# A change to a kernel

A Trainium2 kernel in Tile. Each change is traced through the code before it is run; then its result is given, and at the end why.

## The inputs

From the reference program:

~~~python
D_MODEL = 1024
BATCH = 1
SEQ = 256
DEPTH = 2
N_BRANCH = 4
D_BRANCH = D_MODEL // 2
LRU_BLOCKS = 8
LRU_BLOCK_DIM = D_BRANCH // LRU_BLOCKS
LRU_CONV = 4
LRU_C = 8.0
CONF_CONV = 31
DIFF_HEADS = 4
DIFF_DQK = 64
DIFF_DV = 2 * DIFF_DQK
SPA_HEADS = 4
SPA_DH = D_BRANCH // SPA_HEADS
IDX_HEADS = 8
IDX_DH = 32
TOPK_MAX = 256
ROPE_THETA = 500000.0
ROT_FRACTION_DEN = 4
D_FF = 2816
FFN_CONV = 3
PLE_DIM = 256
Q_BLOCK = 128
RMS_EPS = 1e-6
IN_SIZES = (
    D_BRANCH,
    D_BRANCH,
    2 * D_BRANCH,
    DIFF_HEADS * 2 * DIFF_DQK,
    DIFF_HEADS * 2 * DIFF_DQK,
    DIFF_HEADS * DIFF_DV,
    SPA_HEADS * SPA_DH,
    SPA_DH,
    SPA_DH,
    IDX_HEADS * IDX_DH,
    IDX_DH,
    IDX_HEADS,
)
D_IN = sum(IN_SIZES)
IN_SPLITS = tuple(sum(IN_SIZES[:n]) for n in range(1, len(IN_SIZES)))
kernel_name = "hybrid_gated_branch_decoder"
~~~

The reference program's inputs, by name, type and shape:

~~~text
x: float32 [1, 256, 1024]
p: float32 [2, 1, 256, 256]
norm_mix: float32 [2, 1024]
w_in: float32 [2, 1024, 4648]
w_gate: float32 [2, 4, 1024, 1024]
conv_a_w: float32 [2, 4, 512]
conv_a_b: float32 [2, 512]
lru_w_r: float32 [2, 8, 64, 64]
lru_b_r: float32 [2, 512]
lru_w_i: float32 [2, 8, 64, 64]
lru_b_i: float32 [2, 512]
lru_lambda: float32 [2, 512]
conv_b_w: float32 [2, 31, 512]
conv_b_b: float32 [2, 512]
conv_b_norm: float32 [2, 512]
diff_q_norm: float32 [2, 64]
diff_k_norm: float32 [2, 64]
diff_lq1: float32 [2, 64]
diff_lk1: float32 [2, 64]
diff_lq2: float32 [2, 64]
diff_lk2: float32 [2, 64]
diff_subln: float32 [2, 128]
spa_q_norm: float32 [2, 128]
spa_k_norm: float32 [2, 128]
idx_k_norm: float32 [2, 32]
w_branch: float32 [2, 4, 512, 1024]
w_out: float32 [2, 1024, 1024]
norm_ffn: float32 [2, 1024]
w_up: float32 [2, 1024, 5632]
conv_f_w: float32 [2, 3, 5632]
conv_f_b: float32 [2, 5632]
w_down: float32 [2, 2816, 1024]
ple_gate_norm: float32 [2, 1024]
w_ple_gate: float32 [2, 1024, 1024]
w_ple_in: float32 [2, 256, 1024]
ple_norm: float32 [2, 1024]
~~~

## The kernel

This version passes the check below.

~~~python
import math
from contextlib import ExitStack
import numpy as np
import concourse.bass as bass
import concourse.tile as tile
from concourse import mybir
from concourse._compat import with_exitstack
F32 = mybir.dt.float32
F32R = mybir.dt.float32r
BF16 = mybir.dt.bfloat16
AF = mybir.ActivationFunctionType
ALU = mybir.AluOpType
AX = mybir.AxisListType
PSUM = bass.MemoryType.PSUM
P = 128
L = 2
D = 1024
S = 256
DB = 512
KD = D // P
D_FF = 2816
NG = D_FF // P
EPS = 1e-6
NEG = -1e30
THETA = 500000.0
PIECE = 1024
EARLY = 3
CONVL = True
AFTER = lambda m, l, h: ()
MIX = (0, 3, 2, 1)
MIX_ORDER = (("gate", MIX[0]), ("gate", MIX[1]), ("branch", MIX[0]), ("gate", MIX[2]), ("branch", MIX[1]),
             ("gate", MIX[3]), ("branch", MIX[2]), ("branch", MIX[3]))
EVERY = {0: 5.0, 1: 5.0, 2: 4.0, 3: 3.0, 4: 4.5, 5: 2.8}
_V = {}
_o = 0
for _n, _w in (("norm_mix", 8), ("norm_ffn", 8), ("ple_gate_norm", 8), ("ple_norm", 8), ("conv_a_w", 16),
               ("conv_a_b", 4), ("lru_b_r", 4), ("lru_b_i", 4), ("lru_lambda", 4), ("conv_b_w", 124),
               ("conv_b_b", 4), ("conv_b_norm", 4), ("conv_f_w", 132), ("conv_f_b", 44), ("diff_subln", 1)):
    _V[_n] = (_o, _w)
    _o += _w
NV = _o
_R = {}
_o = 0
for _n, _w in (("diff_q_norm", 64), ("diff_k_norm", 64), ("diff_lq1", 64), ("diff_lk1", 64), ("diff_lq2", 64),
               ("diff_lk2", 64), ("spa_q_norm", 128), ("spa_k_norm", 128), ("idx_k_norm", 32)):
    _R[_n] = (_o, _w)
    _o += _w
NR = _o
_C = {}
_o = 0
for _n, _w in (("ident", 128), ("nc30", 128), ("nc38", 128), ("rope_c", 64), ("rope_s", 128), ("rope_i", 32), ("hmask", 4)):
    _C[_n] = (_o, _w)
    _o += _w
NC = _o
def unit_list():
    u = []
    def tok(key, c0, c1, src="w_in", kt=KD):
        g = PIECE // (c1 - c0)
        u.append((key, src, [(k, g, [(c0, c1)]) for k in range(0, kt, g)]))
    def chan(key, src, c0, kt=KD, g=8):
        u.append((key, src, [(k, min(g, kt - k), [(c0, c0 + P)]) for k in range(0, kt, g)]))
    def bu(n):
        chan(("bv", n), "w_in", 1024 + n * P)
        chan(("bg", n), "w_in", 1536 + n * P)
    u.append((("ple_in", 0), "w_ple_in", [(0, 2, [(0, 512)])]))
    bu(0)
    bu(1)
    tok(("tok", "dq"), 3584, 4096)
    tok(("tok", "dk"), 4096, 4608)
    u.append((("ik", 0), "w_in", [(0, KD, [(4608, 4648), P - 40])]))
    tok(("tok", "cq"), 2048, 2560)
    tok(("tok", "ck"), 2560, 3072)
    tok(("tok", "cv"), 3072, 3584)
    for n in range(8):
        chan(("a", n), "w_in", n * P)
    bu(2)
    bu(3)
    for kind, j in MIX_ORDER:
        for c in (0, 512):
            if kind == "gate":
                tok(("gate", j, c), c, c + 512, ("w_gate", j))
            else:
                tok(("branch", j, c), c, c + 512, ("w_branch", j), 4)
    u.append((("ple_in", 1), "w_ple_in", [(0, 2, [(512, 1024)])]))
    for n in range(8):
        chan(("out", n), "w_out", n * P)
    for g in range(NG):
        chan(("upg", g), "w_up", g * P)
        chan(("upv", g), "w_up", D_FF + g * P)
    for n in range(8):
        chan(("down", n), "w_down", n * P, NG)
    for n in range(8):
        chan(("pg", n), "w_ple_gate", n * P)
    return u
UNITS = unit_list()
NPIECE = sum(len(x[2]) for x in UNITS)
@with_exitstack
def decoder_kernel(ctx: ExitStack, tc: tile.TileContext, w_dram, x_dram, p_dram, vec_dram, row_dram, lru_dram,
                   const_dram, out_dram):
    nc = tc.nc
    A, V, T = nc.scalar, nc.vector, nc.tensor
    cst = ctx.enter_context(tc.tile_pool(name="cst", bufs=1))
    wp = ctx.enter_context(tc.tile_pool(name="wp", bufs=1))
    big = ctx.enter_context(tc.tile_pool(name="big", bufs=1))
    sm = ctx.enter_context(tc.tile_pool(name="sm", bufs=1))
    ps = ctx.enter_context(tc.tile_pool(name="ps", bufs=1, space=PSUM))
    RAW_BUFS, SPLIT_BUFS, LEAD, NBIG = 4, 5, 3, 50
    cnt = [0]
    def nm(s):
        cnt[0] += 1
        return f"{s}_{cnt[0]}"
    def bt(tag="big", bufs=NBIG, dtype=F32):
        return big.tile([P, 2, S], dtype, name=nm("b"), tag=tag, bufs=bufs)
    def st(shape, tag, bufs=1, dtype=F32):
        return sm.tile(shape, dtype, name=nm("s"), tag=tag, bufs=bufs)
    def mmbank():
        return ps.tile([P, 2, S], F32, name=nm("mm"), tag="mm", bufs=4)
    def smbank():
        return ps.tile([P, 4, P], F32, name=nm("sp"), tag="sp", bufs=2)
    def scbank():
        return ps.tile([P, 4, S], F32, name=nm("sc"), tag="sc", bufs=1)
    h = [cst.tile([P, 2, S], F32, name=f"h{i}", tag=f"h{i}") for i in range(4)]
    con = cst.tile([P, NC], F32, name="con", tag="con")
    vec = [cst.tile([P, NV], F32, name=f"vec{l}", tag=f"vec{l}") for l in range(L)]
    nc.scalar.dma_start(vec[0], vec_dram[0])
    ones = cst.tile([P, P], F32, name="ones", tag="ones")
    V.memset(ones, 1.0)
    eps = cst.tile([P, 2], F32, name="eps", tag="eps")
    V.memset(eps[:, 0:1], EPS)
    V.memset(eps[:, 1:2], 4 * EPS)
    def cc(name):
        o, w = _C[name]
        return con[:, o:o + w]
    ident, nc30, nc38, hmask = cc("ident"), cc("nc30"), cc("nc38"), cc("hmask")
    rope_c = cc("rope_c").rearrange("p (b t r) -> p b t r", b=2, t=2)
    rope_s = cc("rope_s").rearrange("p (b t r) -> p b t r", b=2, t=2)
    rope_i = cc("rope_i").rearrange("p (b t r) -> p b t r", b=2, t=2)
    mask_bf = cst.tile([P, 2, P], BF16, name="mask_bf", tag="mask_bf")
    ident_bf, nc30_bf = mask_bf[:, 0, :], mask_bf[:, 1, :]
    stream = []
    pidx = 0
    for l in range(L):
        for key, src, pieces in UNITS:
            for (k0, nk, cols) in pieces:
                n = sum(c if isinstance(c, int) else c[1] - c[0] for c in cols)
                stream.append((pidx, nk, n))
                pidx += 1
    ready = []
    nxt = [0]
    last_lo = [None]
    last_hi = [None]
    last_mm = [None]
    def prep_one():
        if nxt[0] >= len(stream):
            return
        i, nk, n = stream[nxt[0]]
        nxt[0] += 1
        m = nk * n
        raw = wp.tile([P, PIECE], F32, name=nm("raw"), tag="raw", bufs=RAW_BUFS)
        hi = wp.tile([P, PIECE], F32R, name=nm("hi"), tag="hi", bufs=SPLIT_BUFS)
        lo = wp.tile([P, PIECE], F32R, name=nm("lo"), tag="lo", bufs=SPLIT_BUFS)
        nc.sync.dma_start(raw[:, :m], w_dram[i, :, :m])
        last_hi[0] = A.activation(hi[:, :m], raw[:, :m], AF.Copy).ins
        last_lo[0] = V.tensor_tensor(lo[:, :m], raw[:, :m], hi[:, :m].bitcast(F32), op=ALU.subtract).ins
        ready.append((hi[:, :m].rearrange("p (k n) -> p k n", k=nk), lo[:, :m].rearrange("p (k n) -> p k n", k=nk)))
    used = [0]
    def take(npieces):
        while nxt[0] < min(len(stream), used[0] + npieces + LEAD):
            prep_one()
        r = ready[used[0]:used[0] + npieces]
        for q in range(used[0], used[0] + npieces):
            ready[q] = None
        used[0] += npieces
        return r
    def split(dst, src, scale=1.0):
        hi, lo = dst
        if scale == 1.0:
            A.activation(hi, src, AF.Copy)
            V.tensor_tensor(lo, src, hi.bitcast(F32), op=ALU.subtract)
        else:
            A.activation(hi, src, AF.Copy, scale=scale)
            V.scalar_tensor_tensor(lo, src, scale, hi.bitcast(F32), op0=ALU.mult, op1=ALU.subtract)
    def mm3(out, wl, xs, c0, first, last):
        wh, wlo = wl
        nk = len(xs)
        for k in range(nk):
            xh, xl = xs[k]
            a = wh[:, k, c0:c0 + P]
            b = wlo[:, k, c0:c0 + P]
            T.matmul(out, a, xh, start=first and k == 0, stop=False)
            T.matmul(out, a, xl, start=False, stop=False)
            last_mm[0] = T.matmul(out, b, xh, start=False, stop=last and k == nk - 1).ins
    def ktiles(pairs):
        return [(pairs[k // 2][0][:, k % 2, :], pairs[k // 2][1][:, k % 2, :]) for k in range(2 * len(pairs))]
    def chan_unit(bank, j, xs, npieces):
        pcs = take(npieces)
        k = 0
        for i, w in enumerate(pcs):
            nk = w[0].shape[1]
            mm3(bank[:, j, :], w, xs[k:k + nk], 0, i == 0, i == len(pcs) - 1)
            k += nk
    def total(acc):
        V.tensor_tensor(acc[:, 0, :], acc[:, 0, :], acc[:, 1, :], op=ALU.add)
        out = smbank().rearrange("p a b -> p (a b)")[:, :S]
        T.matmul(out, ones, acc[:, 0, :], start=True, stop=True)
        return out
    class Norm:
        def __init__(self, gain):
            self.gain, self.pairs, self.xs = gain, [], []
        def add(self, pair):
            i = len(self.pairs)
            self.pairs.append(pair)
            hi, lo = bt(dtype=F32R), bt(dtype=F32R)
            for j in range(2):
                g = self.gain[:, 2 * i + j:2 * i + j + 1]
                A.activation(hi[:, j, :], pair[:, j, :], AF.Copy, scale=g)
                V.scalar_tensor_tensor(lo[:, j, :], pair[:, j, :], g, hi[:, j, :].bitcast(F32), op0=ALU.mult,
                                       op1=ALU.subtract)
            self.xs.append((hi, lo))
            sq = bt()
            A.activation(sq, pair, AF.Square)
            if i == 0:
                self.acc = sq
            else:
                V.tensor_tensor(self.acc, self.acc, sq, op=ALU.add)
        def finish(self):
            out = total(self.acc)
            self.rs = st([P, S], "rs", 2)
            A.activation(self.rs, out, AF.Sqrt, scale=1.0 / D, bias=eps[:, 0:1])
            V.reciprocal(self.rs, self.rs)
            self.rs2 = self.rs[:, None, :].to_broadcast([P, 2, S])
        def xn(self):
            res = []
            for i, pair in enumerate(self.pairs):
                t = bt()
                for j in range(2):
                    V.scalar_tensor_tensor(t[:, j, :], pair[:, j, :], self.gain[:, 2 * i + j:2 * i + j + 1], self.rs,
                                           op0=ALU.mult, op1=ALU.mult)
                hl = (bt(dtype=F32R), bt(dtype=F32R))
                split(hl, t)
                res.append(hl)
            return res
        def scaled(self, bank):
            t = bt()
            V.tensor_tensor(t, bank, self.rs2, op=ALU.mult)
            return t
    def rope(t, H, W, tab, b):
        rot = W // 4
        half = rot // 2
        q = t[:, :, 0:rot]
        cs = tab[:, b, 0, :][:, None, :].to_broadcast([P, H, rot])
        sn = tab[:, b, 1, :]
        t1 = st([P, P], "rp1", 2)[:, :H * rot].rearrange("p (h r) -> p h r", h=H)
        t2 = st([P, P], "rp2", 2)[:, :H * rot].rearrange("p (h r) -> p h r", h=H)
        V.tensor_tensor(t1, q, cs, op=ALU.mult)
        V.tensor_tensor(t2[:, :, 0:half], q[:, :, half:rot], sn[:, None, 0:half].to_broadcast([P, H, half]), op=ALU.mult)
        V.tensor_tensor(t2[:, :, half:rot], q[:, :, 0:half], sn[:, None, half:rot].to_broadcast([P, H, half]), op=ALU.mult)
        V.tensor_tensor(q, t1, t2, op=ALU.add)
    def load_p(l):
        pT = bt()
        nc.sync.dma_start(pT, p_dram[:, l])
        hl = (bt(dtype=F32R), bt(dtype=F32R))
        split(hl, pT)
        return hl
    for l in range(L):
        vv = vec[l]
        rr = cst.tile([P, NR], F32, name=nm("row"), tag="row")
        lam_init = 0.8 - 0.6 * math.exp(-0.3 * l)
        def vcol(name):
            o, w = _V[name]
            return vv[:, o:o + w]
        def rcol(name):
            o, w = _R[name]
            return rr[:, o:o + w]
        if l == 0:
            ph = load_p(0)
            prep_one()
            for i in range(4):
                nc.sync.dma_start(h[i], x_dram[:, 2 * i:2 * i + 2, :])
            nxt_nrm = Norm(vcol("norm_mix"))
            for i in range(4):
                nxt_nrm.add(h[i])
        pk = [(ph[0][:, k, :], ph[1][:, k, :]) for k in range(2)]
        e = [bt() for _ in range(4)]
        acc = [None]
        def embed(half):
            w = take(1)[0]
            for i in (2 * half, 2 * half + 1):
                bank = mmbank()
                for q in range(2):
                    mm3(bank[:, q, :], w, pk, (2 * (i % 2) + q) * P, True, True)
                sq = bt()
                A.activation(sq, bank, AF.Square)
                if acc[0] is None:
                    acc[0] = sq
                else:
                    V.tensor_tensor(acc[0], acc[0], sq, op=ALU.add)
                for q in range(2):
                    n = 2 * i + q
                    A.activation(e[i][:, q, :], bank[:, q, :], AF.Copy, scale=vcol("ple_norm")[:, n:n + 1])
        embed(0)
        nrm = nxt_nrm
        xsk = ktiles(nrm.xs)
        bbanks = []
        for c in range(2):
            bank = mmbank()
            for j in range(2):
                chan_unit(bank, j, xsk, 1)
                if c == 0 and j == 0:
                    nrm.finish()
            bbanks.append(bank)
        if l == 0:
            nc.sync.dma_start(con, const_dram)
            nc.sync.dma_start(vec[1], vec_dram[1])
        nc.sync.dma_start(rr, row_dram[l:l + 1, :].to_broadcast([P, NR]))
        lw = [bt().rearrange("p a (b c) -> p (a b) c", b=2) for _ in range(2)]
        for i in range(2):
            nc.sync.dma_start(lw[i], lru_dram[l, :, 4 * i:4 * i + 4])
        if l == 0:
            A.activation(ident_bf, ident, AF.Copy)
            A.activation(nc30_bf, nc30, AF.Copy)
        sv = st([P, 44], "sv", 2)
        hbr, hbi, lc2, lc4, b2 = (sv[:, 4 * i:4 * i + 4] for i in range(5))
        z, z2, pz, ee = (sv[:, 20 + 4 * i:24 + 4 * i] for i in range(4))
        dl, neglam, gsub = sv[:, 36:38], sv[:, 38:39], sv[:, 39:40]
        V.tensor_scalar(hbr, vcol("lru_b_r"), 0.5, None, op0=ALU.mult)
        V.tensor_scalar(hbi, vcol("lru_b_i"), 0.5, None, op0=ALU.mult)
        V.tensor_scalar(b2, vcol("conv_b_b"), 2.0, None, op0=ALU.mult)
        V.tensor_scalar(gsub, vcol("diff_subln"), 1.0 - lam_init, None, op0=ALU.mult)
        lam = vcol("lru_lambda")
        A.activation(ee, lam, AF.Abs)
        A.activation(ee, ee, AF.Exp, scale=-1.0)
        V.tensor_scalar(z, ee, 2.0, None, op0=ALU.add)
        V.reciprocal(z, z)
        V.tensor_tensor(z, z, ee, op=ALU.mult)
        V.tensor_tensor(z2, z, z, op=ALU.mult)
        V.tensor_scalar(pz, z2, 1.0 / 17, 1.0 / 15, op0=ALU.mult, op1=ALU.add)
        for d in (13, 11, 9, 7, 5, 3, 1):
            V.tensor_tensor(pz, pz, z2, op=ALU.mult)
            V.tensor_scalar(pz, pz, 1.0 / d, None, op0=ALU.add)
        V.tensor_tensor(pz, pz, z, op=ALU.mult)
        V.tensor_scalar(z2, lam, -1.0, 0.0, op0=ALU.mult, op1=ALU.max)
        V.scalar_tensor_tensor(pz, pz, 2.0, z2, op0=ALU.mult, op1=ALU.add)
        V.tensor_scalar(lc2, pz, -4.0, None, op0=ALU.mult)
        V.tensor_scalar(lc4, pz, -2.0, None, op0=ALU.mult)
        for i, (a, b) in enumerate((("diff_lq1", "diff_lk1"), ("diff_lq2", "diff_lk2"))):
            t = st([P, 64], "lamp", 2)
            V.tensor_tensor(t, rcol(a), rcol(b), op=ALU.mult)
            V.tensor_reduce(dl[:, i:i + 1], t, axis=AX.X, op=ALU.add)
        A.activation(dl, dl, AF.Exp)
        V.tensor_tensor(neglam, dl[:, 1:2], dl[:, 0:1], op=ALU.subtract)
        V.tensor_scalar(neglam, neglam, -lam_init, None, op0=ALU.add)
        hr = sv[:, 40:44]
        tp = smbank()
        for b in range(2):
            T.transpose(tp[:, b, :], nrm.rs[:, b * P:(b + 1) * P], ident)
        A.activation(hr[:, 0:2], tp[:, 0:2, 0], AF.Copy)
        A.activation(hr[:, 2:4], tp[:, 0:2, 0], AF.Copy, scale=0.5)
        def tok_unit(xk, n, npieces):
            pcs = take(npieces)
            outs = []
            outs = [mmbank().rearrange("p a b -> p (a b)")[:, :n] for b in range(2)]
            k = 0
            last = len(xk) - 1
            for wh, wl in pcs:
                for kk in range(wh.shape[1]):
                    for b in range(2):
                        bs = slice(b * P, (b + 1) * P)
                        T.matmul(outs[b], xk[k][0][:, bs], wh[:, kk, :], start=k == 0, stop=False)
                        T.matmul(outs[b], xk[k][0][:, bs], wl[:, kk, :], start=False, stop=False)
                        last_mm[0] = T.matmul(outs[b], xk[k][1][:, bs], wh[:, kk, :], start=False, stop=k == last).ins
                    k += 1
                pump()
            return outs
        raws = {}
        def evac_tok(name):
            outs = tok_unit(xsk, 512, 4)
            ts_ = []
            for b in range(2):
                t = bt().rearrange("p a b -> p (a b)")
                A.activation(t, outs[b], AF.Copy, scale=hr[:, b:b + 1])
                ts_.append(t)
            raws[name] = ts_
        o_pairs = {}
        def side_d():
            dq, dk, ik = raws["dq"], raws["dk"], raws["ik"]
            ms = st([P, 2, 6], "msd", 1)
            for b in range(2):
                for hh in range(4):
                    j = st([P, P], "junk", 2)
                    A.activation(j, dq[b][:, hh * P:(hh + 1) * P], AF.Square, scale=P ** -0.5,
                                 accum_out=ms[:, b, hh:hh + 1])
                j = st([P, P], "junk", 2)
                A.activation(j, dk[b][:, 0:P], AF.Square, scale=P ** -0.5, accum_out=ms[:, b, 4:5])
                j = st([P, P], "junk", 2)
                A.activation(j[:, 0:32], ik[b][:, 0:32], AF.Square, scale=32 ** -0.5, accum_out=ms[:, b, 5:6])
                yield
            A.activation(ms, ms, AF.Sqrt, bias=eps[:, 0:1])
            V.reciprocal(ms, ms)
            yield
            ikZ = st([P, 4, S], "ikZ", 1)
            qT = [bt(), bt()]
            kT = st([P, S], "dkT", 1)
            wi = st([P, 2, 8], "wi", 1)
            for b in range(2):
                bs = slice(b * P, (b + 1) * P)
                V.scalar_tensor_tensor(ik[b][:, 0:32], ik[b][:, 0:32], ms[:, b, 5:6], rcol("idx_k_norm"),
                                       op0=ALU.mult, op1=ALU.mult)
                rope(ik[b][:, 0:32].rearrange("p (h w) -> p h w", h=1), 1, 32, rope_i, b)
                A.activation(wi[:, b, :], ik[b][:, 32:40], AF.Copy, scale=8 ** -0.5 * 32 ** -0.5)
                ikr = st([P, 4, 32], "ikr", 2)
                V.tensor_copy(ikr, ik[b][:, None, 0:32].to_broadcast([P, 4, 32]))
                yield
                t = smbank()
                T.transpose(t[:, 0, :], ikr.rearrange("p h w -> p (h w)"), ident)
                for i in range(4):
                    A.activation(ikZ[:, i, bs], t[:, 0, :], AF.Copy, scale=hmask[:, i:i + 1])
                yield
            excl = []
            for b in range(2):
                bs = slice(b * P, (b + 1) * P)
                Kw = (b + 1) * P
                iq = dk[b][:, 256:512].rearrange("p (h w) -> p h w", h=8)
                rope(iq, 8, 32, rope_i, b)
                yield
                t = smbank()
                for g in range(2):
                    T.transpose(t[:, g, :], iq[:, 4 * g:4 * g + 4, :].rearrange("p h w -> p (h w)"), ident)
                iqT = st([P, 2, P], "iqT", 1)
                A.activation(iqT, t[:, 0:2, :], AF.Copy)
                yield
                sa = st([P, S], "scA", 1)[:, :Kw]
                sb = st([P, S], "scB", 1)[:, :Kw]
                for g in range(2):
                    sc = scbank()
                    for i in range(4):
                        T.matmul(sc[:, i, :Kw], iqT[:, g, :], ikZ[:, i, :Kw], start=True, stop=True)
                    rl = st([P, 4, S], "e4", 2)
                    A.activation(rl[:, :, :Kw], sc[:, :, :Kw], AF.Relu)
                    for i in range(4):
                        hh = 4 * g + i
                        w = wi[:, b, hh:hh + 1]
                        if hh == 0:
                            V.tensor_scalar(sa, rl[:, i, :Kw], w, None, op0=ALU.mult)
                        else:
                            V.scalar_tensor_tensor(sa, rl[:, i, :Kw], w, sa, op0=ALU.mult, op1=ALU.add)
                    yield
                V.tensor_tensor(sa[:, bs], sa[:, bs], nc38, op=ALU.add)
                cur, oth = sa, sb
                for r in range(8):
                    m8 = st([P, 8], "m8", 2)
                    V.max(m8, cur)
                    V.match_replace(oth, m8, cur, -3e38)
                    cur, oth = oth, cur
                    if r % 2:
                        yield
                ex = st([P, S], "excl", 2, BF16)[:, :Kw]
                V.tensor_scalar(ex, cur, -2e38, NEG, op0=ALU.is_gt, op1=ALU.mult)
                V.tensor_tensor(ex[:, bs], ex[:, bs], nc30_bf, op=ALU.add)
                excl.append(ex)
                yield
            for b in range(2):
                bs = slice(b * P, (b + 1) * P)
                for hh in range(4):
                    q = dq[b][:, hh * P:(hh + 1) * P]
                    V.scalar_tensor_tensor(q, q, ms[:, b, hh:hh + 1], rcol("spa_q_norm"), op0=ALU.mult, op1=ALU.mult)
                V.scalar_tensor_tensor(dk[b][:, 0:P], dk[b][:, 0:P], ms[:, b, 4:5], rcol("spa_k_norm"),
                                       op0=ALU.mult, op1=ALU.mult)
                rope(dq[b].rearrange("p (h w) -> p h w", h=4), 4, P, rope_s, b)
                rope(dk[b][:, 0:P].rearrange("p (h w) -> p h w", h=1), 1, P, rope_s, b)
                yield
                t = smbank()
                for hh in range(4):
                    T.transpose(t[:, hh, :], dq[b][:, hh * P:(hh + 1) * P], ident)
                for i in range(2):
                    A.activation(qT[i][:, :, bs], t[:, 2 * i:2 * i + 2, :], AF.Copy)
                t = smbank()
                T.transpose(t[:, 0, :], dk[b][:, 0:P], ident)
                A.activation(kT[:, bs], t[:, 0, :], AF.Copy)
                yield
            od = [(bt(dtype=F32R), bt(dtype=F32R)) for _ in range(2)]
            o_pairs[3] = od
            sc_ = P ** -0.5
            for b in range(2):
                bs = slice(b * P, (b + 1) * P)
                Kw = (b + 1) * P
                nk = b + 1
                sc = scbank()
                for hh in range(4):
                    T.matmul(sc[:, hh, :Kw], qT[hh // 2][:, hh % 2, bs], kT[:, :Kw], start=True, stop=False)
                    T.matmul(sc[:, hh, :Kw], ident_bf, excl[b], start=False, stop=True)
                e = st([P, 4, S], "e4", 2)
                mx = st([P, 12], "mx", 2)
                V.tensor_reduce(mx[:, 0:4], sc[:, :, :Kw], axis=AX.X, op=ALU.max)
                V.tensor_scalar(mx[:, 4:8], mx[:, 0:4], -sc_, None, op0=ALU.mult)
                for hh in range(4):
                    A.activation(e[:, hh, :Kw], sc[:, hh, :Kw], AF.Exp, scale=sc_, bias=mx[:, 4 + hh:5 + hh],
                                 accum_out=mx[:, 8 + hh:9 + hh])
                yield
                V.reciprocal(mx[:, 8:12], mx[:, 8:12])
                for hh in range(4):
                    A.activation(e[:, hh, :Kw], e[:, hh, :Kw], AF.Copy, scale=mx[:, 8 + hh:9 + hh])
                yield
                pts = []
                for kb in range(nk):
                    t = smbank()
                    for hh in range(4):
                        T.transpose(t[:, hh, :], e[:, hh, kb * P:(kb + 1) * P], ident)
                    pt = bt().rearrange("p a (b c) -> p (a b) c", b=2)
                    A.activation(pt, t, AF.Copy)
                    pts.append(pt)
                yield
                o = smbank()
                for kb in range(nk):
                    T.matmul(o, dk[kb][:, P:2 * P], pts[kb], start=kb == 0, stop=kb == nk - 1)
                for i in range(2):
                    split((od[i][0][:, :, bs], od[i][1][:, :, bs]), o[:, 2 * i:2 * i + 2, :])
                yield
        def side_c():
            cq, ck, cv = raws["cq"], raws["ck"], raws["cv"]
            ms = st([P, 2, 2, 8], "msc", 1)
            for b in range(2):
                for i, t in enumerate((cq, ck)):
                    j = bt().rearrange("p a b -> p (a b)")
                    A.activation(j, t[b], AF.Square, scale=0.125)
                    V.tensor_reduce(ms[:, b, i, :], j.rearrange("p (h w) -> p h w", h=8), axis=AX.X, op=ALU.add)
                    yield
            A.activation(ms, ms, AF.Sqrt, bias=eps[:, 0:1])
            V.reciprocal(ms, ms)
            qs = st([P, 2, 8], "qs", 1)
            V.tensor_scalar(qs, ms[:, :, 0, :], 0.125, None, op0=ALU.mult)
            yield
            qT = [bt(), bt()]
            kT = [bt(), bt()]
            for b in range(2):
                bs = slice(b * P, (b + 1) * P)
                for i, (t, dst, g) in enumerate(((ck, kT, "diff_k_norm"), (cq, qT, "diff_q_norm"))):
                    i = 1 - i
                    v3 = t[b].rearrange("p (h w) -> p h w", h=8)
                    if i == 1:
                        for m in range(8):
                            A.activation(v3[:, m, :], v3[:, m, :], AF.Copy, scale=ms[:, b, 1, m:m + 1])
                    V.tensor_tensor(v3, v3, rcol(g)[:, None, :].to_broadcast([P, 8, 64]), op=ALU.mult)
                    rope(v3, 8, 64, rope_c, b)
                    yield
                    tp = smbank()
                    for hh in range(4):
                        T.transpose(tp[:, hh, :], t[b][:, hh * P:(hh + 1) * P], ident)
                    for m in range(2):
                        A.activation(dst[m][:, :, bs], tp[:, 2 * m:2 * m + 2, :], AF.Copy)
                    yield
            osb = [bt().rearrange("p a (b c) -> p (a b) c", b=2) for _ in range(2)]
            mo = st([P, 2, 4], "mo", 1)
            for b in range(2):
                bs = slice(b * P, (b + 1) * P)
                Kw = (b + 1) * P
                nk = b + 1
                for hp in range(2):
                    sc = scbank()
                    for hh in range(2):
                        for c in range(2):
                            hd = 2 * hp + hh
                            cs = slice(c * 64, (c + 1) * 64)
                            T.matmul(sc[:, 2 * c + hh, :Kw], qT[hp][cs, hh, bs], kT[hp][cs, hh, :Kw], start=True, stop=False)
                            T.matmul(sc[:, 2 * c + hh, bs], ident_bf, nc30_bf, start=False, stop=True)
                    mx = st([P, 16], "mxc", 2)
                    V.tensor_reduce(mx[:, 0:4], sc[:, :, :Kw], axis=AX.X, op=ALU.max)
                    sq = qs[:, b, 4 * hp:4 * hp + 4].rearrange("p (h c) -> p c h", c=2)
                    V.scalar_tensor_tensor(mx[:, 4:8].rearrange("p (c h) -> p c h", c=2),
                                           mx[:, 0:4].rearrange("p (c h) -> p c h", c=2), -1.0, sq,
                                           op0=ALU.mult, op1=ALU.mult)
                    e = st([P, 4, S], "e4", 2)
                    for m in range(4):
                        A.activation(e[:, m, :Kw], sc[:, m, :Kw], AF.Exp, scale=sq[:, m // 2, m % 2:m % 2 + 1],
                                     bias=mx[:, 4 + m:5 + m],
                                     accum_out=mx[:, 8 + m:9 + m])
                    yield
                    V.reciprocal(mx[:, 8:12], mx[:, 8:12])
                    V.tensor_scalar(mx[:, 12:14], mx[:, 10:12], neglam, None, op0=ALU.mult)
                    for hh in range(2):
                        A.activation(e[:, hh, :Kw], e[:, hh, :Kw], AF.Copy, scale=mx[:, 8 + hh:9 + hh])
                        V.scalar_tensor_tensor(e[:, hh, :Kw], e[:, 2 + hh, :Kw], mx[:, 12 + hh:13 + hh], e[:, hh, :Kw],
                                               op0=ALU.mult, op1=ALU.add)
                    yield
                    tp = smbank()
                    for hh in range(2):
                        for kb in range(nk):
                            T.transpose(tp[:, 2 * hh + kb, :], e[:, hh, kb * P:(kb + 1) * P], ident)
                    at = bt().rearrange("p a (b c) -> p (a b) c", b=2)
                    if nk == 2:
                        A.activation(at, tp, AF.Copy)
                    else:
                        A.activation(at[:, 0:4:2, :], tp[:, 0:4:2, :], AF.Copy)
                    yield
                    o = smbank()
                    for hh in range(2):
                        hd = 2 * hp + hh
                        for kb in range(nk):
                            T.matmul(o[:, hh, :], at[:, 2 * hh + kb, :], cv[kb][:, hd * P:(hd + 1) * P],
                                     start=kb == 0, stop=kb == nk - 1)
                    A.activation(osb[b][:, 2 * hp:2 * hp + 2, :], o[:, 0:2, :], AF.Copy)
                    for hh in range(2):
                        j = st([P, P], "junk", 2)
                        A.activation(j, osb[b][:, 2 * hp + hh, :], AF.Square, scale=P ** -0.5,
                                     accum_out=mo[:, b, 2 * hp + hh:2 * hp + hh + 1])
                    yield
            A.activation(mo, mo, AF.Sqrt, bias=eps[:, 0:1])
            V.reciprocal(mo, mo)
            oc = [(bt(dtype=F32R), bt(dtype=F32R)) for _ in range(2)]
            o_pairs[2] = oc
            for b in range(2):
                bs = slice(b * P, (b + 1) * P)
                V.tensor_tensor(osb[b], osb[b], mo[:, b, :][:, :, None].to_broadcast([P, 4, P]), op=ALU.mult)
            yield
            for b in range(2):
                bs = slice(b * P, (b + 1) * P)
                tp = smbank()
                for hd in range(4):
                    T.transpose(tp[:, hd, :], osb[b][:, hd, :], ident)
                for i in range(2):
                    hi, lo = oc[i][0][:, :, bs], oc[i][1][:, :, bs]
                    A.activation(hi, tp[:, 2 * i:2 * i + 2, :], AF.Copy, scale=gsub)
                    V.scalar_tensor_tensor(lo, tp[:, 2 * i:2 * i + 2, :], gsub, hi.bitcast(F32), op0=ALU.mult,
                                           op1=ALU.subtract)
                yield
        xa, ga = [], []
        def evac_a(bank, i):
            w, bb = vcol("conv_a_w"), vcol("conv_a_b")
            t = bt()
            for j in range(2):
                c = 2 * i + j
                A.activation(t[:, j, :], bank[:, j, :], AF.Identity, scale=w[:, 4 * c + 3:4 * c + 4],
                             bias=bb[:, c:c + 1])
            for j in range(2):
                c = 2 * i + j
                for d in (1, 2, 3):
                    V.scalar_tensor_tensor(t[:, j, d:], bank[:, j, :S - d], w[:, 4 * c + 3 - d:4 * c + 4 - d],
                                           t[:, j, d:], op0=ALU.mult, op1=ALU.add)
            xa.append(t)
        def evac_ga(x, i):
            ga.append(x)
        def side_a():
            oa = []
            o_pairs[0] = oa
            for i in range(2):
                xc = xa[i]
                sc = scbank()
                br, bi = sc[:, 0:2, :], sc[:, 2:4, :]
                for j in range(2):
                    T.matmul(br[:, j, :], lw[0][:, 2 * i + j, :], xc[:, j, :], start=True, stop=True)
                for j in range(2):
                    T.matmul(bi[:, j, :], lw[1][:, 2 * i + j, :], xc[:, j, :], start=True, stop=True)
                tr, ti, av, tv = (bt() for q in range(4))
                for j in range(2):
                    c = 2 * i + j
                    A.activation(tr[:, j, :], br[:, j, :], AF.Tanh, scale=0.5, bias=hbr[:, c:c + 1])
                    A.activation(ti[:, j, :], bi[:, j, :], AF.Tanh, scale=0.5, bias=hbi[:, c:c + 1])
                for j in range(2):
                    c = 2 * i + j
                    A.activation(av[:, j, :], tr[:, j, :], AF.Exp, scale=lc2[:, c:c + 1], bias=lc2[:, c:c + 1])
                    A.activation(tv[:, j, :], tr[:, j, :], AF.Tanh, scale=lc4[:, c:c + 1], bias=lc4[:, c:c + 1])
                yield
                V.scalar_tensor_tensor(ti, ti, 1.0, xc, op0=ALU.add, op1=ALU.mult)
                A.activation(tv, tv, AF.Sqrt, scale=-0.25)
                V.scalar_tensor_tensor(tv, av, 1.0, tv, op0=ALU.add, op1=ALU.mult)
                V.tensor_tensor(ti, ti, tv, op=ALU.mult)
                for j in range(2):
                    V.tensor_tensor_scan(tr[:, j, :], av[:, j, :], ti[:, j, :], 0.0, op0=ALU.mult, op1=ALU.add)
                yield
                x = ga[i]
                A.activation(av, x, AF.Square, scale=math.sqrt(0.044715))
                V.scalar_tensor_tensor(av, av, 1.0, x, op0=ALU.add, op1=ALU.mult)
                A.activation(av, av, AF.Tanh, scale=math.sqrt(2.0 / math.pi))
                V.scalar_tensor_tensor(av, av, 1.0, x, op0=ALU.add, op1=ALU.mult)
                V.scalar_tensor_tensor(tr, av, 0.5, tr, op0=ALU.mult, op1=ALU.mult)
                hl = (bt(dtype=F32R), bt(dtype=F32R))
                split(hl, tr)
                oa.append(hl)
                yield
        ypad = st([P, 4, S + 30], "ypad", 1)
        V.memset(ypad[:, :, 0:30], 0.0)
        def evac_b(bank, c):
            t = st([P, S], "tb", 2)
            A.activation(t, bank[:, 1, :], AF.Tanh, scale=0.5)
            V.scalar_tensor_tensor(ypad[:, c, 30:], t, 1.0, bank[:, 0, :], op0=ALU.add, op1=ALU.mult)
        def conv(i):
            w = vcol("conv_b_w")
            y = conv_y[i]
            for c in (2 * i, 2 * i + 1):
                A.activation(y[:, c % 2, :], ypad[:, c, 0:S], AF.Identity, scale=w[:, 31 * c:31 * c + 1],
                             bias=b2[:, c:c + 1])
            yield
            for d in range(1, 31):
                with tc.issue_after(last_lo[0]) if CONVL else ExitStack():
                    for c in (2 * i, 2 * i + 1):
                        t = y[:, c % 2, :]
                        V.scalar_tensor_tensor(t, ypad[:, c, d:d + S], w[:, 31 * c + d:31 * c + d + 1], t,
                                               op0=ALU.mult, op1=ALU.add)
                yield
        def side_b():
            drain(4)
            drain(5)
            ob = []
            o_pairs[1] = ob
            y = conv_y
            sq = [bt(), bt()]
            for i in range(2):
                A.activation(sq[i], y[i], AF.Square)
            V.tensor_tensor(sq[0], sq[0], sq[1], op=ALU.add)
            bank = total(sq[0])
            rs = st([P, S], "rs", 2)
            A.activation(rs, bank, AF.Sqrt, scale=1.0 / DB, bias=eps[:, 1:2])
            V.reciprocal(rs, rs)
            yield
            g = vcol("conv_b_norm")
            for i in range(2):
                for j in range(2):
                    V.scalar_tensor_tensor(y[i][:, j, :], y[i][:, j, :], g[:, 2 * i + j:2 * i + j + 1], rs,
                                           op0=ALU.mult, op1=ALU.mult)
                t = bt()
                A.activation(t, y[i], AF.Tanh, scale=0.5)
                V.scalar_tensor_tensor(t, t, 1.0, y[i], op0=ALU.add, op1=ALU.mult)
                hl = (bt(dtype=F32R), bt(dtype=F32R))
                split(hl, t, 0.5)
                ob.append(hl)
                yield
        sides = {}
        def pump(t=2.6):
            for k in list(sides):
                g = sides[k]
                g[1] += t
                while g[1] >= g[2]:
                    g[1] -= g[2]
                    with ExitStack() as st_:
                        for ins in AFTER(last_mm[0], last_lo[0], last_hi[0]):
                            st_.enter_context(tc.issue_after(ins))
                        try:
                            next(g[0])
                        except StopIteration:
                            del sides[k]
                            break
        def side(k, gen, every):
            sides[k] = [gen, 0.0, every]
        def drain(k):
            if k in sides:
                for _ in sides.pop(k)[0]:
                    pass
        for c in range(2):
            evac_b(nrm.scaled(bbanks[c]), c)
        conv_y = [bt() for _ in range(2)]
        side(4, conv(0), EVERY[4])
        evac_tok("dq")
        evac_tok("dk")
        bank = mmbank()
        chan_unit(bank, 0, xsk, 1)
        t = st([40, S], "ikc", 1)
        A.activation(t, bank[0:40, 0, :], AF.Copy)
        raws["ik"] = []
        tp = smbank()
        for b in range(2):
            T.transpose(tp[:, b, 0:40], t[:, b * P:(b + 1) * P], ident[0:40, 0:40])
            ik = st([P, 40], "tok40", 2)
            A.activation(ik, tp[:, b, 0:40], AF.Copy, scale=hr[:, b:b + 1])
            raws["ik"].append(ik)
        side(3, side_d(), EVERY[3])
        evac_tok("cq")
        evac_tok("ck")
        evac_tok("cv")
        side(2, side_c(), EVERY[2])
        for fn in (evac_a, evac_ga):
            for i in range(2):
                bank = mmbank()
                for j in range(2):
                    chan_unit(bank, j, xsk, 1)
                    pump()
                fn(nrm.scaled(bank), i)
        side(0, side_a(), EVERY[0])
        for c in (2, 3):
            bank = mmbank()
            for j in range(2):
                chan_unit(bank, j, xsk, 1)
                pump()
            evac_b(nrm.scaled(bank), c)
        side(5, conv(1), EVERY[5])
        mixed = {}
        gates = {}
        def gate(j):
            for c in range(2):
                outs = tok_unit(xsk, 512, 4)
                for b in range(2):
                    g = bt().rearrange("p a b -> p (a b)")
                    A.activation(g, outs[b], AF.Tanh, scale=hr[:, 2 + b:3 + b])
                    gates[j, c, b] = g
        def branch(j):
            drain(j)
            ok = ktiles(o_pairs[j])
            for c in range(2):
                outs = tok_unit(ok, 512, 2)
                for b in range(2):
                    g = gates.pop((j, c, b))
                    if j == MIX[0]:
                        mixed[c, b] = bt().rearrange("p a b -> p (a b)")
                        V.scalar_tensor_tensor(mixed[c, b], g, 1.0, outs[b], op0=ALU.add, op1=ALU.mult)
                    else:
                        V.scalar_tensor_tensor(g, g, 1.0, outs[b], op0=ALU.add, op1=ALU.mult)
                        V.tensor_tensor(mixed[c, b], mixed[c, b], g, op=ALU.add)
        for kind, j in MIX_ORDER:
            if (kind, j) == ("branch", MIX[2]):
                side(1, side_b(), EVERY[1])
            (gate if kind == "gate" else branch)(j)
        embed(1)
        ms_ = []
        for i in range(4):
            hl = (bt(dtype=F32R), bt(dtype=F32R))
            tp = smbank()
            for q in range(2):
                n = 2 * i + q
                for b in range(2):
                    T.transpose(tp[:, 2 * q + b, :], mixed[n // 4, b][:, (n % 4) * P:(n % 4 + 1) * P], ident)
            split(hl, tp.rearrange("p (a b) c -> p a (b c)", a=2))
            ms_.append(hl)
        mk = ktiles(ms_)
        nrm = Norm(vcol("norm_ffn"))
        for i in range(4):
            bank = mmbank()
            for q in range(2):
                chan_unit(bank, q, mk, 1)
            V.scalar_tensor_tensor(h[i], bank, 0.5, h[i], op0=ALU.mult, op1=ALU.add)
            nrm.add(h[i])
        ebank = total(acc[0])
        rs = st([P, S], "rs", 2)
        A.activation(rs, ebank, AF.Sqrt, scale=4.0 / D, bias=eps[:, 1:2])
        V.reciprocal(rs, rs)
        for i in range(4):
            V.tensor_tensor(e[i], e[i], rs[:, None, :].to_broadcast([P, 2, S]), op=ALU.mult)
        w, bb = vcol("conv_f_w"), vcol("conv_f_b")
        hid = []
        xsk = ktiles(nrm.xs)
        early = []
        for g in range(EARLY):
            bank = mmbank()
            for s_ in range(2):
                chan_unit(bank, s_, xsk, 1)
                if g == 0 and s_ == 0:
                    nrm.finish()
            early.append(bank)
        fk = ktiles(nrm.xn())
        for g2 in range(NG // 2):
            cf = st([P, 4, S], "e4", 2)
            pair = bt()
            for q in range(2):
                g = 2 * g2 + q
                if g < EARLY:
                    bank = nrm.scaled(early[g])
                else:
                    bank = mmbank()
                    for s_ in range(2):
                        chan_unit(bank, s_, fk, 1)
                for s_ in range(2):
                    c = g + s_ * NG
                    A.activation(cf[:, 2 * q + s_, :], bank[:, s_, :], AF.Identity, scale=w[:, 3 * c + 2:3 * c + 3],
                                 bias=bb[:, c:c + 1])
                for d in (1, 2):
                    for s_ in range(2):
                        c = g + s_ * NG
                        t = cf[:, 2 * q + s_, d:]
                        V.scalar_tensor_tensor(t, bank[:, s_, :S - d], w[:, 3 * c + 2 - d:3 * c + 3 - d], t,
                                               op0=ALU.mult, op1=ALU.add)
                sl = st([P, S], "tb", 2)
                A.activation(sl, cf[:, 2 * q, :], AF.Silu)
                V.tensor_tensor(pair[:, q, :], sl, cf[:, 2 * q + 1, :], op=ALU.mult)
            hl = (bt(dtype=F32R), bt(dtype=F32R))
            split(hl, pair)
            hid.append(hl)
        if l + 1 < L:
            ph = load_p(l + 1)
        hk = ktiles(hid)
        nrm = Norm(vcol("ple_gate_norm"))
        for i in range(4):
            bank = mmbank()
            for q in range(2):
                chan_unit(bank, q, hk, 3)
            V.tensor_tensor(h[i], bank, h[i], op=ALU.add)
            nrm.add(h[i])
        xsk = ktiles(nrm.xs)
        for i in range(4):
            bank = mmbank()
            for q in range(2):
                chan_unit(bank, q, xsk, 1)
                if i == 0 and q == 0:
                    nrm.finish()
            t = nrm.scaled(bank)
            A.activation(t, t, AF.Tanh, scale=0.5)
            V.scalar_tensor_tensor(t, t, 1.0, e[i], op0=ALU.add, op1=ALU.mult)
            V.tensor_tensor(h[i], t, h[i], op=ALU.add)
            if l + 1 < L:
                if i == 0:
                    nxt_nrm = Norm(vec[l + 1][:, _V["norm_mix"][0]:_V["norm_mix"][0] + 8])
                nxt_nrm.add(h[i])
            else:
                nc.scalar.dma_start(out_dram[:, 2 * i:2 * i + 2, :], h[i])
def _rope_rows(head_dim):
    rot = head_dim // 4
    inv = np.float32(THETA) ** (-np.arange(0, rot, 2, dtype=np.float32) / np.float32(rot))
    ang = np.arange(S, dtype=np.float32)[:, None] * inv[None, :].astype(np.float32)
    c, s = np.cos(ang), np.sin(ang)
    t = np.stack([np.concatenate([c, c], 1), np.concatenate([-s, s], 1)], 1)
    return t.reshape(2, P, 2, rot).transpose(1, 0, 2, 3).reshape(P, -1).astype(np.float32)
def _constants():
    c = np.zeros((P, NC), np.float32)
    r = np.arange(P)
    future = r[None, :] > r[:, None]
    parts = {"ident": np.eye(P, dtype=np.float32), "nc30": np.where(future, np.float32(NEG), np.float32(0)),
             "nc38": np.where(future, np.float32(-1e38), np.float32(0)), "rope_c": _rope_rows(64),
             "rope_s": _rope_rows(128), "rope_i": _rope_rows(32),
             "hmask": (r[:, None] // 32 == np.arange(4)[None, :]).astype(np.float32)}
    for n, a in parts.items():
        o, w = _C[n]
        c[:, o:o + w] = a
    return c
def _chan(a):
    a = np.asarray(a)
    if a.ndim == 1:
        a = a[None]
    t, c = a.shape
    return a.reshape(t, c // P, P).transpose(2, 1, 0).reshape(P, -1)
def _pack(inp):
    w = np.zeros((L * NPIECE, P, PIECE), np.float32)
    i = 0
    for l in range(L):
        for key, src, pieces in UNITS:
            m = inp[src][l] if isinstance(src, str) else inp[src[0]][l, src[1]]
            for k0, nk, cols in pieces:
                b = np.concatenate([np.zeros((nk * P, c), np.float32) if isinstance(c, int) else
                                    m[k0 * P:(k0 + nk) * P, c[0]:c[1]] for c in cols], axis=1)
                n = b.shape[1]
                w[i, :, :nk * n] = b.reshape(nk, P, n).transpose(1, 0, 2).reshape(P, nk * n)
                i += 1
    x = inp["x"][0].T.reshape(KD, P, S).transpose(1, 0, 2)
    p = inp["p"][:, 0].transpose(0, 2, 1).reshape(L, 2, P, S).transpose(2, 0, 1, 3)
    vec = np.zeros((L, P, NV), np.float32)
    row = np.zeros((L, NR), np.float32)
    lru = np.zeros((L, P, 8, P), np.float32)
    for l in range(L):
        for n, (o, wd) in _V.items():
            vec[l, :, o:o + wd] = _chan(inp[n][l])
        for n, (o, wd) in _R.items():
            row[l, o:o + wd] = inp[n][l]
        for q, n in enumerate(("lru_w_r", "lru_w_i")):
            for g in range(8):
                s = slice((g % 2) * 64, (g % 2) * 64 + 64)
                lru[l, s, 4 * q + g // 2, s] = inp[n][l, g]
    return {"w": w, "x": x, "p": p, "vec": vec, "row": row, "lru": lru, "const": _constants()}
def kernel(**inputs):
    import concourse.bacc as _bacc
    import concourse.tile as _tile
    from concourse.bass_utils import run_bass_kernel_spmd as _run
    packed = _pack({k: np.asarray(v) for k, v in inputs.items()})
    nc = _bacc.Bacc("TRN2", target_bir_lowering=False, num_devices=1)
    arrays, args = {}, []
    for name in ("w", "x", "p", "vec", "row", "lru", "const"):
        a = np.ascontiguousarray(packed[name])
        arrays[f"in_{name}_dram"] = a
        args.append(nc.dram_tensor(f"in_{name}_dram", a.shape, mybir.dt.from_np(a.dtype), kind="ExternalInput").ap())
    args.append(nc.dram_tensor("out_0_dram", (P, KD, S), F32, kind="ExternalOutput").ap())
    with _tile.TileContext(nc) as tc:
        decoder_kernel(tc, *args)
    r = _run(nc, [arrays], core_ids=[0])
    o = r.results[0]["out_0_dram"]
    return np.ascontiguousarray(o.transpose(1, 0, 2).reshape(D, S).T)[None]
~~~

## The check

Each version is built for the chip and then run in the instruction-level simulator with its race detector on. The run must end, and the outputs must be finite and agree with the reference within bounds. A version can fail by a data race, a semaphore race, a deadlock, NaN or inf, wrong values, a read of memory that it has not written, or a refusal by the build. The simulator fills memory that was never written with NaN and refuses most reads of bytes that still belong to an earlier tile. Tile gives a tile its slot at its first write; tiles of one tag take their slots in the order in which the code first writes them, while other ready work may be reordered; a deadlock over slots is found when the kernel is built. The race detector takes semaphore waits and drains, with what follows from them, as order. Queue order serves between TensorE's matmuls and transposes, except in the row-tile case below; on another engine it does not order a compute instruction's write after an earlier compute instruction's read, whatever the distance. It also counts as data races, when nothing orders them, two engines on one PSUM bank and 32-partition quadrant, reads included; two matmuls from different row tiles of one tiling mode into one bank and quadrant; and two Pool instructions in which different Q7 cores both read or both write the same 16 partitions, the cores being counted from each operand's start partition. A wait on an engine's compute instruction covers its earlier compute instructions. Most reads of SBUF or PSUM bytes last written under another tensor's name are refused, padding included.

## Change 1, to the kernel above

~~~diff
--- before.py
+++ after.py
@@ -24,7 +24,7 @@
 NEG = -1e30
 THETA = 500000.0
 PIECE = 1024
-EARLY = 3
+EARLY = 4
 CONVL = True
 AFTER = lambda m, l, h: ()
 MIX = (0, 3, 2, 1)
@@ -199,11 +199,20 @@
             nk = w[0].shape[1]
             mm3(bank[:, j, :], w, xs[k:k + nk], 0, i == 0, i == len(pcs) - 1)
             k += nk
-    def total(acc):
-        V.tensor_tensor(acc[:, 0, :], acc[:, 0, :], acc[:, 1, :], op=ALU.add)
-        out = smbank().rearrange("p a b -> p (a b)")[:, :S]
-        T.matmul(out, ones, acc[:, 0, :], start=True, stop=True)
-        return out
+    def rnorm(acc, scale, bias):
+        t = smbank()
+        for b in range(2):
+            for j in range(2):
+                T.matmul(t[:, 0, b:b + 1], acc[:, j, b * P:(b + 1) * P], ones[:, 0:1], start=j == 0, stop=j == 1)
+        rt = st([P, 2], "rt", 4)
+        A.activation(rt, t[:, 0, 0:2], AF.Sqrt, scale=scale, bias=bias)
+        V.reciprocal(rt, rt)
+        t = smbank()
+        for b in range(2):
+            T.matmul(t[:, b, :], rt[:, b:b + 1].to_broadcast([P, P]), ident, start=True, stop=True)
+        rs = st([P, S], "rs", 3)
+        A.activation(rs, t[:, 0:2, :].rearrange("p a b -> p (a b)"), AF.Copy)
+        return rt, rs
     class Norm:
         def __init__(self, gain):
             self.gain, self.pairs, self.xs = gain, [], []
@@ -224,10 +233,7 @@
             else:
                 V.tensor_tensor(self.acc, self.acc, sq, op=ALU.add)
         def finish(self):
-            out = total(self.acc)
-            self.rs = st([P, S], "rs", 2)
-            A.activation(self.rs, out, AF.Sqrt, scale=1.0 / D, bias=eps[:, 0:1])
-            V.reciprocal(self.rs, self.rs)
+            self.rt, self.rs = rnorm(self.acc, 1.0 / D, eps[:, 0:1])
             self.rs2 = self.rs[:, None, :].to_broadcast([P, 2, S])
         def xn(self):
             res = []
@@ -351,11 +357,8 @@
         V.tensor_tensor(neglam, dl[:, 1:2], dl[:, 0:1], op=ALU.subtract)
         V.tensor_scalar(neglam, neglam, -lam_init, None, op0=ALU.add)
         hr = sv[:, 40:44]
-        tp = smbank()
-        for b in range(2):
-            T.transpose(tp[:, b, :], nrm.rs[:, b * P:(b + 1) * P], ident)
-        A.activation(hr[:, 0:2], tp[:, 0:2, 0], AF.Copy)
-        A.activation(hr[:, 2:4], tp[:, 0:2, 0], AF.Copy, scale=0.5)
+        A.activation(hr[:, 0:2], nrm.rt, AF.Copy)
+        A.activation(hr[:, 2:4], nrm.rt, AF.Copy, scale=0.5)
         def tok_unit(xk, n, npieces):
             pcs = take(npieces)
             outs = []
@@ -610,7 +613,8 @@
             o_pairs[2] = oc
             for b in range(2):
                 bs = slice(b * P, (b + 1) * P)
-                V.tensor_tensor(osb[b], osb[b], mo[:, b, :][:, :, None].to_broadcast([P, 4, P]), op=ALU.mult)
+                for hd in range(4):
+                    A.activation(osb[b][:, hd, :], osb[b][:, hd, :], AF.Copy, scale=mo[:, b, hd:hd + 1])
             yield
             for b in range(2):
                 bs = slice(b * P, (b + 1) * P)
@@ -668,11 +672,8 @@
                     V.tensor_tensor_scan(tr[:, j, :], av[:, j, :], ti[:, j, :], 0.0, op0=ALU.mult, op1=ALU.add)
                 yield
                 x = ga[i]
-                A.activation(av, x, AF.Square, scale=math.sqrt(0.044715))
-                V.scalar_tensor_tensor(av, av, 1.0, x, op0=ALU.add, op1=ALU.mult)
-                A.activation(av, av, AF.Tanh, scale=math.sqrt(2.0 / math.pi))
-                V.scalar_tensor_tensor(av, av, 1.0, x, op0=ALU.add, op1=ALU.mult)
-                V.scalar_tensor_tensor(tr, av, 0.5, tr, op0=ALU.mult, op1=ALU.mult)
+                A.activation(av, x, AF.Gelu_apprx_tanh)
+                V.tensor_tensor(tr, av, tr, op=ALU.mult)
                 hl = (bt(dtype=F32R), bt(dtype=F32R))
                 split(hl, tr)
                 oa.append(hl)
@@ -707,10 +708,7 @@
             for i in range(2):
                 A.activation(sq[i], y[i], AF.Square)
             V.tensor_tensor(sq[0], sq[0], sq[1], op=ALU.add)
-            bank = total(sq[0])
-            rs = st([P, S], "rs", 2)
-            A.activation(rs, bank, AF.Sqrt, scale=1.0 / DB, bias=eps[:, 1:2])
-            V.reciprocal(rs, rs)
+            _, rs = rnorm(sq[0], 1.0 / DB, eps[:, 1:2])
             yield
             g = vcol("conv_b_norm")
             for i in range(2):
@@ -718,10 +716,9 @@
                     V.scalar_tensor_tensor(y[i][:, j, :], y[i][:, j, :], g[:, 2 * i + j:2 * i + j + 1], rs,
                                            op0=ALU.mult, op1=ALU.mult)
                 t = bt()
-                A.activation(t, y[i], AF.Tanh, scale=0.5)
-                V.scalar_tensor_tensor(t, t, 1.0, y[i], op0=ALU.add, op1=ALU.mult)
+                A.activation(t, y[i], AF.Silu)
                 hl = (bt(dtype=F32R), bt(dtype=F32R))
-                split(hl, t, 0.5)
+                split(hl, t)
                 ob.append(hl)
                 yield
         sides = {}
@@ -827,10 +824,7 @@
                 chan_unit(bank, q, mk, 1)
             V.scalar_tensor_tensor(h[i], bank, 0.5, h[i], op0=ALU.mult, op1=ALU.add)
             nrm.add(h[i])
-        ebank = total(acc[0])
-        rs = st([P, S], "rs", 2)
-        A.activation(rs, ebank, AF.Sqrt, scale=4.0 / D, bias=eps[:, 1:2])
-        V.reciprocal(rs, rs)
+        _, rs = rnorm(acc[0], 4.0 / D, eps[:, 1:2])
         for i in range(4):
             V.tensor_tensor(e[i], e[i], rs[:, None, :].to_broadcast([P, 2, S]), op=ALU.mult)
         w, bb = vcol("conv_f_w"), vcol("conv_f_b")
~~~

### Trace

1. Hunks in diff order.
 - `EARLY = 4`: one more PSUM bank of tag `mm` (bufs=4) is held in `early`.
 - `total` is replaced by `rnorm`: two `sp` banks, new tag `rt` ([P, 2], bufs 4), tag `rs` from 2 to 3 buffers, and reads of `ones`, `ident`, `eps`.
 - `Norm.finish` calls `rnorm` and stores `self.rt` and `self.rs`.
 - `hr` is copied from `nrm.rt`; two transposes and an `sp` bank go.
 - `side_c`: one Vector multiply becomes eight Scalar copies scaled by `mo`.
 - `side_a`: the hand-written gelu becomes `AF.Gelu_apprx_tanh` and one multiply.
 - `side_b`: `rnorm`, then `AF.Silu`, and `split` without the 0.5.
 - The ple norm uses `rnorm(acc[0], 4.0 / D, eps[:, 1:2])`.

2. `EARLY = 4`. Do four held banks starve a later one? g=0..3 write four `mm` banks, and `finish` uses only `sp` banks. `xn` uses no bank. At g2=0, `nrm.scaled(early[0])` and `scaled(early[1])` read two banks; g2=1 reads the other two. The first new `mmbank()` is g=4 in g2=2, after all four reads in code order. The fourth bank of the early loop waits only on the `h` updates before it. It closes there. The weights of g=3 use `xsk` with raw gain and are scaled afterwards, as for g=0..2.

3. `rnorm`, first half, shapes. `acc[:, j, b*P:(b+1)*P]` is [128 channels, 128 tokens] as stationary and `ones[:, 0:1]` as moving, so the output is [128 tokens, 1] in column b of `t[:, 0, :]`. For b=0, j=0 starts and j=1 accumulates. For b=1 the start clears the bank's written-bits, but the b=0 group is finished and only bits are cleared, not data, as the Trainium skill's PSUM page states. Column 0 survives. The sum covers 256 channels per pair over accumulated pairs, which is the same total as before.

4. `rnorm`, second half. `rt` holds 1/sqrt per token, token on the partition. The stationary `rt[:, b:b+1].to_broadcast([P, P])` is [128 tokens, 128 columns] with step 0; against `ident` it gives out[m, n] = rt[n] on every row m. The Copy of `t[:, 0:2, :]` gives `rs` as [P, 256]. The arithmetic holds provided `ident` holds the identity matrix.

5. Who writes `ident` before each first read? `ident` is `cc("ident")`, that is `con[:, 0:128]`. The only writer of `con` in the printed code is `nc.sync.dma_start(con, const_dram)`. It stands in the `if l == 0:` block after the loop over `bbanks`. In layer 0 the order is `embed(0)`, then `for c in range(2)` with `for j in range(2)`: `chan_unit(bank, j, xsk, 1)`, and at c=0, j=0, `nrm.finish()`. That call now runs `rnorm`, and its second pair of matmuls reads `ident`. The DMA of `con` is emitted only after c=1, j=1.

6. Did the passing code read `con` there? `total` read `ones`, written by `V.memset(ones, 1.0)` at the top, and `finish` read `eps[:, 0:1]`, also memset at the top. Its first readers of `ident` were the `A.activation(ident_bf, ident, AF.Copy)` and the `hr` transposes, both after the DMA. So the earlier order was sound and the new read is moved ahead of it.

7. Could scheduling move the DMA ahead of the read? Dependencies are taken from the order in which accesses are traced. A read traced before the write is a write-after-read: the DMA must wait for the matmul, not the reverse. Also the slot of `con` is given at its first write, which has not happened when the matmul is traced. No other tile writes those bytes under the name `con`. The matmul therefore reads a tile with no writer on every schedule. In layer 1 the read would be good, but layer 0 comes first.

8. The other places, briefly. `hr` from `nrm.rt`: [P, 2] with token b*128+p, the same values the transposes extracted. `rt` has four buffers and its readers are near.

9. `side_c`: `osb[b][:, hd, :]` scaled in place by `mo[:, b, hd:hd+1]`, one column per head; same product, ScalarE, SBUF.

10. `side_a`: `av` is gelu(x), so `tr = av * tr`; formerly 0.5·x·(1+tanh)·tr. Same value up to the table. Function support in the simulator is not shown by the printed lines. `side_b`: Silu(y) equals 0.5·y·(1+tanh(y/2)), so dropping the 0.5 in `split` matches.

11. Space, in bytes per partition: `big` 50·2048 = 102400; `wp` 4·4096 + 10·4096 = 57344; `cst` 8192 + 2448 + 2984 + 512 + 8 + 512 + 2688 = 17344; `sm`, with `rs` at 3072, `rt` at 32, `e4` at 8192, `ypad` at 4576 and the rest, 34064. Total 211152. Rounding small tiles up to 32 bytes adds about 240. Against about 208 KiB = 212992 (the SBUF page of the Trainium skill) it fits, narrowly. PSUM: 4 `mm`, 2 `sp`, and `sc` of 4 KiB (two banks) make eight banks, unchanged.

12. Weighing. The banks, arithmetic and space close. The read of `con` in layer 0's `finish` before its only DMA does not close and is met on every schedule, near the start. The forecast is a failure as a read of memory never written; a NaN reaching the outputs or a builder refusal would be other faces of the same fault.

Verdict before the run: it reads memory that it has not written, or goes out of bounds (chance of passing: 3 in 100).

### Result

The version read memory that it had not written, or went out of bounds.

~~~text
RuntimeError: Attempt to read data for sbuf tensor con_74 (id: 10) accessed memory that's uninitialized
~~~

## Trying a fix

Step 5 found it: `con_74` (id 10) in the message is `con`, read through `ident` by the second matmuls of `rnorm`. The repair must trace the `con` load before layer 0's `finish`; beside the `h` loads it precedes every reader, `ident_bf` included.

~~~diff
--- before.py
+++ after.py
@@ -284,4 +284,5 @@
             for i in range(4):
                 nc.sync.dma_start(h[i], x_dram[:, 2 * i:2 * i + 2, :])
+            nc.sync.dma_start(con, const_dram)
             nxt_nrm = Norm(vcol("norm_mix"))
             for i in range(4):
@@ -317,5 +318,4 @@
             bbanks.append(bank)
         if l == 0:
-            nc.sync.dma_start(con, const_dram)
             nc.sync.dma_start(vec[1], vec_dram[1])
         nc.sync.dma_start(rr, row_dram[l:l + 1, :].to_broadcast([P, NR]))
~~~

The only write of `con` is now traced before `embed(0)` and `finish`, so Tile makes the `ident` matmuls wait for its completion. It is the same single DMA into a bufs=1 tile, so space and slot counts stay. What remains open is what the first fault hid: the simulator's `Gelu_apprx_tanh`, and small rounding differences reaching the top-k choice. Both look minor, so a pass is likely. Chance of passing: 86 in 100.

The patched version passed the check.

The run confirms that the load, traced before layer 0's `finish`, clears the refusal, and that the refusal hid no second fault that the check finds; the patched version was not run on a chip. The patch cures the fault: the matmuls now wait for a real producer. All of change 1 stays, and only the load's later place in the sync queue is given up. By the code, a place directly after the `vec[0]` load would also serve (not run).

## Why change 1 failed

The rule comes from the check's text: a version can fail by a read of memory that it has not written. Before the change, `finish` took its constants from `ones` and `eps`, both memset at the top. A chip would be harmed too (not run): by the code, `rs` would be a product with whatever bytes lay in that memory instead of the identity.

The trace in hindsight. The forecast was right for the right cause. Step 5 decided it, step 6 showed why the old code was safe, and step 7 that later tracing gives the DMA no way ahead of the read.

Step 1 is false in "one Vector multiply becomes eight Scalar copies": the removed line ran once for each of two b, so two multiplies become eight copies. The byte total 211152 in step 11 recounts correctly.

Step 10 left open whether the simulator supports `AF.Gelu_apprx_tanh`; the patched version, which keeps it, passed. That pass also settles that the space fits, and that the four held `mm` banks and the `rt` arithmetic hold in the simulator.

To carry over. When a helper is rewritten to read a further tile, check that a write of the bytes it reads stands in the code before the helper's earliest call.
